# Start-up of the tensor engine: how the constant table is split over two loads, filler matmuls around the first memory transposes, and where the first waits stand

A Trainium2 kernel in raw Bass, reviewed for correctness before it was run.

## The reference

~~~python
import math
import jax, jax.numpy as jnp
from jax import lax
import numpy as np
D_MODEL = 1024
BATCH = 1
SEQ = 256
DEPTH = 2
Q_BLOCK = 128
A_HEADS = 4
A_DH = 64
A_DV = 2 * A_DH
B_HEADS = 8
B_DH = 64
B_PATTERNS = ((128, 1), (512, 4), (2048, 16))
C_HEADS = 8
C_Q_RANK = 384
C_KV_RANK = 256
C_NOPE = 64
C_ROPE = 32
C_DV = 64
ROPE_THETA = 10000.0
N_BRANCHES = 3
BRANCH_WIDTH = A_HEADS * A_DV
MEM_TOKENS = 256
X_HEADS = 4
X_DH = 64
N_GROUPS = 4
EXPERTS_PER_GROUP = 8
N_EXPERTS = N_GROUPS * EXPERTS_PER_GROUP
TOP_K = 2
D_EXPERT = 512
EXPERT_BLOCK = 128
NORM_EPS = 1e-6
COL_SIZES = (A_HEADS * 2 * A_DH, A_HEADS * 2 * A_DH, A_HEADS * A_DV,
             B_HEADS * B_DH, B_HEADS * B_DH, B_HEADS * B_DH,
             C_Q_RANK, C_KV_RANK, C_ROPE, N_BRANCHES * D_MODEL)
IN_COLS = sum(COL_SIZES)
kernel_name = 'hybrid_gated_encoder_block'
def _rms_norm(x, g):
    xf = x.astype(jnp.float32)
    y = xf * lax.rsqrt(jnp.mean(xf * xf, axis=-1, keepdims=True) + NORM_EPS)
    return (y * g.astype(jnp.float32)).astype(x.dtype)
def _to_blocks(a):
    b, s = a.shape[:2]
    a = a.reshape((b, s // Q_BLOCK, Q_BLOCK) + a.shape[2:])
    return jnp.moveaxis(a, 1, 0)
def _from_blocks(a):
    a = jnp.moveaxis(a, 0, 1)
    return a.reshape((a.shape[0], a.shape[1] * a.shape[2]) + a.shape[3:])
def _alibi_slopes(n):
    return jnp.exp2(-8.0 * jnp.arange(1, n + 1, dtype=jnp.float32) / n)
def _rope_angles(pos, dim):
    inv = ROPE_THETA ** (-jnp.arange(0, dim, 2, dtype=jnp.float32) / dim)
    return pos.astype(jnp.float32)[..., None] * inv
def _apply_rope(x, ang):
    half = x.shape[-1] // 2
    cos = jnp.cos(ang).astype(x.dtype)
    sin = jnp.sin(ang).astype(x.dtype)
    x1, x2 = x[..., :half], x[..., half:]
    return jnp.concatenate([x1 * cos - x2 * sin, x2 * cos + x1 * sin], axis=-1)
def _split_cols(proj):
    out, start = [], 0
    for n in COL_SIZES:
        out.append(proj[..., start:start + n])
        start += n
    return out
def _diff_attention(q, k, v, pos, lam, slopes):
    scale = A_DH ** -0.5
    def block(args):
        qb, pb = args
        sc = jnp.einsum('bqhcd,bkhcd->bhcqk', qb, k).astype(jnp.float32) * scale
        dist = jnp.abs(pb[:, :, None] - pos[:, None, :]).astype(jnp.float32)
        sc = sc - slopes[None, :, None, None, None] * dist[:, None, None]
        p = jax.nn.softmax(sc, axis=-1)
        attn = p[:, :, 0] - lam * p[:, :, 1]
        return jnp.einsum('bhqk,bkhd->bqhd', attn.astype(v.dtype), v)
    return _from_blocks(lax.map(block, (_to_blocks(q), _to_blocks(pos))))
def _dilated_pattern(q, k, v, slopes, window, dilation):
    b, s, h, dh = q.shape
    half = window // (2 * dilation)
    pad = half * dilation
    kp = jnp.pad(k, ((0, 0), (pad, pad), (0, 0), (0, 0)))
    vp = jnp.pad(v, ((0, 0), (pad, pad), (0, 0), (0, 0)))
    offs = (jnp.arange(2 * half + 1) - half) * dilation
    bias = -slopes[:, None] * jnp.abs(offs).astype(jnp.float32)[None, :]
    scale = dh ** -0.5
    def block(args):
        qb, t0 = args
        kpos = t0 + jnp.arange(Q_BLOCK)[:, None] + offs[None, :]
        valid = (kpos >= 0) & (kpos < s)
        kb = jnp.take(kp, kpos + pad, axis=1)
        vb = jnp.take(vp, kpos + pad, axis=1)
        sc = jnp.einsum('bqhd,bqkhd->bhqk', qb, kb).astype(jnp.float32) * scale
        sc = jnp.where(valid[None, None], sc + bias[None, :, None, :], -jnp.inf)
        lse = jax.nn.logsumexp(sc, axis=-1)
        p = jnp.exp(sc - lse[..., None])
        o = jnp.einsum('bhqk,bqkhd->bqhd', p.astype(v.dtype), vb)
        return o, jnp.swapaxes(lse, 1, 2)
    starts = jnp.arange(s // Q_BLOCK, dtype=jnp.int32) * Q_BLOCK
    o, lse = lax.map(block, (_to_blocks(q), starts))
    return _from_blocks(o), _from_blocks(lse)
def _dilated_attention(q, k, v, slopes):
    outs, lses = [], []
    for window, dilation in B_PATTERNS:
        o, l = _dilated_pattern(q, k, v, slopes, window, dilation)
        outs.append(o)
        lses.append(l)
    w = jax.nn.softmax(jnp.stack(lses), axis=0)
    return jnp.sum(w[..., None].astype(q.dtype) * jnp.stack(outs), axis=0)
def _mla_attention(cq, ckv, ckr, pos, q_norm_g, w_uq, kv_norm_g, w_ukv):
    b, s, _ = cq.shape
    q = (_rms_norm(cq, q_norm_g) @ w_uq).reshape(b, s, C_HEADS, C_NOPE + C_ROPE)
    kv = (_rms_norm(ckv, kv_norm_g) @ w_ukv).reshape(b, s, C_HEADS, C_NOPE + C_DV)
    q_nope, q_rope = q[..., :C_NOPE], q[..., C_NOPE:]
    k_nope, v = kv[..., :C_NOPE], kv[..., C_NOPE:]
    ang = _rope_angles(pos, C_ROPE)
    q_rope = _apply_rope(q_rope, ang[:, :, None, :])
    k_rope = _apply_rope(ckr, ang)
    scale = (C_NOPE + C_ROPE) ** -0.5
    def block(args):
        qn, qr = args
        sc = (jnp.einsum('bqhd,bkhd->bhqk', qn, k_nope)
              + jnp.einsum('bqhr,bkr->bhqk', qr, k_rope)).astype(jnp.float32) * scale
        p = jax.nn.softmax(sc, axis=-1)
        return jnp.einsum('bhqk,bkhd->bqhd', p.astype(v.dtype), v)
    o = _from_blocks(lax.map(block, (_to_blocks(q_nope), _to_blocks(q_rope))))
    return o.reshape(b, s, C_HEADS * C_DV)
def _cross_attention(h, m, w_xq, w_xkv, w_xo):
    b, s, _ = h.shape
    q = (h @ w_xq).reshape(b, s, X_HEADS, X_DH)
    kv = (m @ w_xkv).reshape(b, m.shape[1], 2, X_HEADS, X_DH)
    k, v = kv[:, :, 0], kv[:, :, 1]
    sc = jnp.einsum('bqhd,bkhd->bhqk', q, k).astype(jnp.float32) * (X_DH ** -0.5)
    p = jax.nn.softmax(sc, axis=-1)
    o = jnp.einsum('bhqk,bkhd->bqhd', p.astype(v.dtype), v).reshape(b, s, X_HEADS * X_DH)
    return o @ w_xo
def _hier_moe(h, w_group, b_group, w_router, b_router, w1, w3, w2):
    b, s, d = h.shape
    xt = h.reshape(-1, d)
    t = xt.shape[0]
    g_prob = jax.nn.softmax((xt @ w_group + b_group).astype(jnp.float32), axis=-1)
    p_g, g_sel = lax.top_k(g_prob, 1)
    e_logits = (xt @ w_router + b_router).astype(jnp.float32).reshape(t, N_GROUPS, EXPERTS_PER_GROUP)
    e_in = jnp.take_along_axis(e_logits, g_sel[:, :, None], axis=1)[:, 0]
    top_v, top_i = lax.top_k(e_in, TOP_K)
    gate = p_g * jax.nn.softmax(top_v, axis=-1)
    eid = (g_sel * EXPERTS_PER_GROUP + top_i).reshape(-1)
    tok = jnp.repeat(jnp.arange(t, dtype=jnp.int32), TOP_K)
    wts = gate.reshape(-1)
    n = eid.shape[0]
    order = jnp.argsort(eid)
    se, stok, sw = eid[order], tok[order], wts[order]
    counts = jnp.bincount(eid, length=N_EXPERTS)
    start = jnp.cumsum(counts) - counts
    padded = (counts + EXPERT_BLOCK - 1) // EXPERT_BLOCK * EXPERT_BLOCK
    pend = jnp.cumsum(padded)
    pstart = pend - padded
    dest = pstart[se] + (jnp.arange(n) - start[se])
    n_blocks = (n + EXPERT_BLOCK - 1) // EXPERT_BLOCK + N_EXPERTS
    rows = n_blocks * EXPERT_BLOCK
    row_tok = jnp.zeros((rows,), jnp.int32).at[dest].set(stok)
    row_w = jnp.zeros((rows,), h.dtype).at[dest].set(sw.astype(h.dtype))
    blk_e = jnp.minimum(jnp.searchsorted(pend, jnp.arange(n_blocks) * EXPERT_BLOCK, side='right'),
                        N_EXPERTS - 1)
    xr = xt[row_tok].reshape(n_blocks, EXPERT_BLOCK, d)
    def expert_block(args):
        xb, e = args
        return (jax.nn.silu(xb @ w1[e]) * (xb @ w3[e])) @ w2[e]
    yr = lax.map(expert_block, (xr, blk_e)).reshape(rows, d)
    y = jax.ops.segment_sum(yr * row_w[:, None], row_tok, num_segments=t)
    return y.reshape(b, s, d)
def setup_inputs(seed: int = 0) -> dict:
    key = jax.random.key(seed)
    ks = jax.random.split(key, 32)
    f32 = jnp.float32
    def nrm(k, shape, scale):
        return jax.random.normal(k, shape, f32) * scale
    def gain(k, shape):
        return 1.0 + 0.05 * jax.random.normal(k, shape, f32)
    L, D = DEPTH, D_MODEL
    return {
        'x': nrm(ks[0], (BATCH, SEQ, D), 1.0),
        'mem': nrm(ks[1], (BATCH, MEM_TOKENS, D), 1.0),
        'positions': jnp.broadcast_to(jnp.arange(SEQ, dtype=jnp.int32), (BATCH, SEQ)),
        'mix_norm_g': gain(ks[2], (L, D)),
        'w_in': nrm(ks[3], (L, D, IN_COLS), D ** -0.5),
        'diff_lambda': nrm(ks[4], (L, 4, A_DH), 0.1),
        'diff_subln_g': gain(ks[5], (L, A_DV)),
        'mla_q_norm_g': gain(ks[6], (L, C_Q_RANK)),
        'w_uq': nrm(ks[7], (L, C_Q_RANK, C_HEADS * (C_NOPE + C_ROPE)), C_Q_RANK ** -0.5),
        'mla_kv_norm_g': gain(ks[8], (L, C_KV_RANK)),
        'w_ukv': nrm(ks[9], (L, C_KV_RANK, C_HEADS * (C_NOPE + C_DV)), C_KV_RANK ** -0.5),
        'w_branch': nrm(ks[10], (L, N_BRANCHES, BRANCH_WIDTH, D), BRANCH_WIDTH ** -0.5),
        'w_out': nrm(ks[11], (L, D, D), D ** -0.5),
        'cross_norm_g': gain(ks[12], (L, D)),
        'mem_norm_g': gain(ks[13], (L, D)),
        'w_xq': nrm(ks[14], (L, D, X_HEADS * X_DH), D ** -0.5),
        'w_xkv': nrm(ks[15], (L, D, 2 * X_HEADS * X_DH), D ** -0.5),
        'w_xo': nrm(ks[16], (L, X_HEADS * X_DH, D), (X_HEADS * X_DH) ** -0.5),
        'ffn_norm_g': gain(ks[17], (L, D)),
        'w_group': nrm(ks[18], (L, D, N_GROUPS), D ** -0.5),
        'b_group': nrm(ks[19], (L, N_GROUPS), 0.01),
        'w_router': nrm(ks[20], (L, D, N_EXPERTS), D ** -0.5),
        'b_router': nrm(ks[21], (L, N_EXPERTS), 0.01),
        'w1': nrm(ks[22], (L, N_EXPERTS, D, D_EXPERT), D ** -0.5),
        'w3': nrm(ks[23], (L, N_EXPERTS, D, D_EXPERT), D ** -0.5),
        'w2': nrm(ks[24], (L, N_EXPERTS, D_EXPERT, D), D_EXPERT ** -0.5),
        'final_norm_g': gain(ks[25], (D,)),
    }
def reference(x, mem, positions, mix_norm_g, w_in, diff_lambda, diff_subln_g,
              mla_q_norm_g, w_uq, mla_kv_norm_g, w_ukv, w_branch, w_out,
              cross_norm_g, mem_norm_g, w_xq, w_xkv, w_xo,
              ffn_norm_g, w_group, b_group, w_router, b_router, w1, w3, w2,
              final_norm_g):
    b, s, d = x.shape
    slopes_a = _alibi_slopes(A_HEADS)
    slopes_b = _alibi_slopes(B_HEADS)
    for l in range(DEPTH):
        h = _rms_norm(x, mix_norm_g[l])
        aq, ak, av, bq, bk, bv, cq, ckv, ckr, gates = _split_cols(h @ w_in[l])
        lq = diff_lambda[l].astype(jnp.float32)
        lam_init = 0.8 - 0.6 * math.exp(-0.3 * l)
        lam = jnp.exp(jnp.sum(lq[0] * lq[1])) - jnp.exp(jnp.sum(lq[2] * lq[3])) + lam_init
        oa = _diff_attention(aq.reshape(b, s, A_HEADS, 2, A_DH), ak.reshape(b, s, A_HEADS, 2, A_DH),
                             av.reshape(b, s, A_HEADS, A_DV), positions, lam, slopes_a)
        oa = (_rms_norm(oa, diff_subln_g[l]) * (1.0 - lam_init)).reshape(b, s, BRANCH_WIDTH)
        ob = _dilated_attention(bq.reshape(b, s, B_HEADS, B_DH), bk.reshape(b, s, B_HEADS, B_DH),
                                bv.reshape(b, s, B_HEADS, B_DH), slopes_b).reshape(b, s, BRANCH_WIDTH)
        oc = _mla_attention(cq, ckv, ckr, positions, mla_q_norm_g[l], w_uq[l],
                            mla_kv_norm_g[l], w_ukv[l])
        br = jnp.einsum('bsnc,ncd->bsnd', jnp.stack([oa, ob, oc], axis=2), w_branch[l])
        g = jax.nn.sigmoid(gates.reshape(b, s, N_BRANCHES, d))
        x = x + jnp.sum(g * br, axis=2) @ w_out[l]
        x = x + _cross_attention(_rms_norm(x, cross_norm_g[l]), _rms_norm(mem, mem_norm_g[l]),
                                 w_xq[l], w_xkv[l], w_xo[l])
        x = x + _hier_moe(_rms_norm(x, ffn_norm_g[l]), w_group[l], b_group[l], w_router[l],
                          b_router[l], w1[l], w3[l], w2[l])
    return _rms_norm(x, final_norm_g)
_drawn_inputs = setup_inputs
def setup_inputs(seed=0):
    import zlib
    import numpy as np
    out = dict(_drawn_inputs(seed))
    spreads = {}
    factors = {'mla_q_norm_g': 3.007, 'mla_kv_norm_g': 2.775, 'cross_norm_g': 3.116, 'b_router': 2.749}
    for name, (base, spread) in spreads.items():
        noise = np.random.default_rng([zlib.crc32(name.encode()), seed]).standard_normal(out[name].shape)
        drawn = base * np.exp(spread * noise) if base else spread * noise
        out[name] = __import__('jax').numpy.asarray(drawn.astype(out[name].dtype))
    for name, factor in factors.items():
        out[name] = (out[name] * factor).astype(out[name].dtype)
    return out
~~~

## The kernel before

This version passed the check below.

Parts that the change does not touch are left out, as marked.

~~~python
import math
from contextlib import ExitStack
import concourse.bass as bass
from concourse import mybir
F32 = mybir.dt.float32
I32 = mybir.dt.int32
U32 = mybir.dt.uint32
ALU = mybir.AluOpType
ACT = mybir.ActivationFunctionType
AX_X = mybir.AxisListType.X
P = 128
DEPTH, D, SEQ = 2, 1024, 256
KD = D // P
TT = SEQ // P
A_HEADS, A_DH, A_DV = 4, 64, 128
B_HEADS, B_DH = 8, 64
B_PATTERNS = ((128, 1), (512, 4), (2048, 16))
C_HEADS, C_NOPE, C_ROPE, C_DV = 8, 64, 32, 64
C_Q_RANK, C_KV_RANK = 384, 256
C_DH = C_NOPE + C_ROPE
ROPE_THETA = 10000.0
X_HEADS, X_DH = 4, 64
N_BRANCHES, WIDTH = 3, 512
N_GROUPS, PER_GROUP, N_EXPERTS, D_EXPERT = 4, 8, 32, 512
EPS = 1e-6
TWO_PI = (6.28125, 0.0019350051879882812, 3.0199159795e-07)
NORM_BANKS = (3, 4, 6, 7)
SUM_BANKS = (0, 1, 2, 5)
CROSS_BANKS = (0, 1, 3, 4)
TURN_BANKS = {(1, 0): ((3, 0), (4, 0), (6, 0), (7, 0)), (1, 1): ((0, 0), (2, 0), (0, 2), (2, 2)),
              (2, 0): ((6, 0), (7, 0), (0, 0), (5, 0)), (2, 1): ((1, 0), (7, 2), (0, 2), (5, 2))}
SETUP_ANGLES = 24
ROUTE_STEPS = 26
ROOT_STEPS, HALF_ROOT_STEPS = 10, 12
ROOT_START = 0x5F3759DF
FAR = -1e30
RING = 12
SLOT = 2048
CAP = 32
QUAD = 4
QUADS = N_EXPERTS // QUAD
PASSES = SEQ // CAP
NPB = 3
ROWS_IN, ROWS_OUT = SLOT // D_EXPERT, SLOT // D
CHECK = 4
MEM_SQUARES, MEM_ROOT, MEM_TURN, MEM_KEYS, MEM_VALUES = 2, 3, 5, 6, 7
OFF_AQ, OFF_AK, OFF_AV = 0, 512, 1024
OFF_BQ, OFF_BK, OFF_BV = 1536, 2048, 2560
OFF_CQ, OFF_CKR, OFF_GATE = 3072, 3712, 3744
C_ID, C_BEFORE, C_ONES, C_SWAP, C_IOTA, C_GID, C_INV, C_LAM = 0, 128, 256, 384, 416, 449, 481, 482
C_STRIP = 488
STRIP = SEQ + P
N_CONST = C_STRIP + B_HEADS * STRIP
# ... lines 54 to 57 left out
def shape_constants():
# ... lines 59 to 65 left out
    for i in range(half):
        c[C_NOPE + half + i, C_SWAP + i] = -1.0
        c[C_NOPE + i, C_SWAP + half + i] = 1.0
    c[:, C_IOTA:C_IOTA + N_EXPERTS + 1] = np.arange(N_EXPERTS + 1)
    c[:, C_GID:C_GID + N_EXPERTS] = np.arange(N_EXPERTS) // PER_GROUP
    inv = np.float32(ROPE_THETA) ** (-np.arange(0, C_ROPE, 2, dtype=np.float32) / np.float32(C_ROPE))
    c[C_NOPE:C_DH, C_INV] = np.concatenate([inv, inv])
    for layer in range(DEPTH):
        c[:, C_LAM + layer] = lam_init(layer)
# ... lines 75 to 78 left out
    for h, s in enumerate(slopes(B_HEADS)):
        c[:, C_STRIP + h * STRIP:C_STRIP + (h + 1) * STRIP] = many - s * dist
    return c
TURNS = [("in", c) for c in range(0, OFF_BV, 256)] + [("in", c) for c in range(OFF_CQ, 3584, 256)]
TURNS += [("in_last", 3584), ("in", OFF_BV), ("in", OFF_BV + 256), ("uq", 0), ("uq", 384), ("ukv", 0)]
EARLY = 4
GATES = [(_pair, _n) for _pair in range(4) for _n in range(N_BRANCHES)]
T_GATE, T_BRANCH, LATE, PRODUCTS = {}, {}, [], []
# ... lines 87 to 100 left out
T_OUT = len(TURNS)
TURNS += [("out", (_half, _kg)) for _half in range(2) for _kg in range(2)]
EXTRA = 9
AHEAD = [KD + i for i in range(7)] + [2 * KD, 2 * KD + 1]
EMPTY = -(len(TURNS) - EXTRA) % RING
TURNS += EMPTY * [("empty", 0)]
Q_BASE = len(TURNS) - EXTRA
PER_QUAD = 2 * KD + 2 * (D_EXPERT // P)
PER_LAYER = Q_BASE + QUADS * PER_QUAD
assert PER_QUAD % RING == 0 and Q_BASE % RING == 0
JOBS = [(n, i, 1, e) for i, (n, e) in enumerate(
# ... lines 112 to 121 left out
JOB_NAMES = [j[0] for j in JOBS]
FILL = {0: ["av0"], 1: ["av1", "bq0"], 2: ["bq1"], 3: ["bk0"], 4: ["bk1"], 5: ["c0"], 6: ["c1"], 7: ["c2"],
        8: ["bv0"], 9: ["cs"], 10: ["bv1"], 11: ["cq0", "cq1"], 12: ["cq2", "cq3", "ckr"], 13: ["ck0", "ck1", "cr0"],
        14: ["cr1", "ck2"], 15: ["ck3", "cr2"], 16: ["cv0", "cr3"], 17: ["cv1"], 18: ["g0"], 19: ["as0", "as1"],
        20: ["g1"], 22: ["g2"], 24: ["g3"]}
assert JOB_NAMES[4:] == [n for i in sorted(FILL) for n in FILL[i]]
A0, B0, C0, X0, NI = 0, 8, 16, 24, 28
PRODUCED = X0 // 2 + NI - X0
OUTS = 14
SQUARES, SQUARES_AT = 10, (0, 2, 6)
TURNED, TURNED_AT = 12, (0, 4, 8)
COPIES, COPIES_AT = 10, (0, 2, 6)
ROOTS, ROOTS_AT = 2 * ROOT_STEPS + 4 * HALF_ROOT_STEPS, (0, 2 * ROOT_STEPS, 2 * ROOT_STEPS + 2 * HALF_ROOT_STEPS)
def unit(i):
    return divmod(i, 2) if i < X0 else (X0 // 2 + (i - X0) % 2, (i - X0) // 2)
LAG_T, LAG_PV, LAG_OUT = 2, 3, 4
def count_before(kind, n):
    return sum(kind(j) for j in JOBS[:n + 1])
def bass_hybrid_encoder(nc, x_in, mem_in, pos_in, mix_norm_g, w_in, diff_lambda, diff_subln_g, mla_q_norm_g,
                        w_uq, mla_kv_norm_g, w_ukv, w_branch, w_out, cross_norm_g, mem_norm_g, w_xq, w_xkv,
                        w_xo, ffn_norm_g, w_group, b_group, w_router, b_router, w1, w3, w2, final_norm_g,
                        consts, out):
    ctx = ExitStack()
    with ctx:
        def sb(name, shape, dt=F32):
            return ctx.enter_context(nc.sbuf_tensor(name, shape, dt))
        def sem(name):
            return ctx.enter_context(nc.semaphore(name))
        ring = sb("ring", [P, RING, SLOT])
        con = sb("con", [P, C_STRIP])
        shared = sb("shared", [P, B_HEADS * STRIP + 5 * SEQ])
        strips = shared[:, 0:B_HEADS * STRIP]
# ... lines 154 to 187 left out
        banks = ctx.enter_context(nc.psum_tensor("banks", [P, 8, 512], F32))
        bank = [banks[:, i, :] for i in range(8)]
        ident = con[:, C_ID:C_ID + P]
        ones = con[:, C_ONES:C_ONES + P]
        before = con[:, C_BEFORE:C_BEFORE + P]
        places = con[:, C_IOTA + 1:C_IOTA + 1 + CAP]
        h_rows = h[:, :, :].rearrange("p t (g r f) -> p t g r f", f=P, r=ROWS_IN)
        oBC = h[:, :, :].rearrange("p t (c n) -> p (t c) n", n=SEQ)
# ... lines 196 to 201 left out
        NR = N_GROUPS + N_EXPERTS
# ... lines 203 to 237 left out
        extra_in = [sem(f"extra{i}_in") for i in range(EXTRA)]
        id_in, con_in, x_in_s, pos_in_s, cols_in, lam_in = (sem(n) for n in ("id_in", "con_in", "x_arrived", "pos_in", "cols_in", "lam_in"))
        strips_in, eps_set = sem("strips_in"), sem("eps_set")
        gain_in, gain_used = sem("gain_in"), sem("gain_used")
# ... lines 242 to 290 left out
        N_MADE = sum(not j[2] for j in JOBS)
        N_COPIED = {e: sum(j[3] == e for j in JOBS) for e in ("act", "dve")}
        def wait_made(eng, l, name):
            n = JOB_NAMES.index(name)
            if JOBS[n][2]:
                wait_free(eng, l, JOBS[n][1])
            else:
                eng.wait_ge(made, l * N_MADE + count_before(lambda j: not j[2], n))
        def wait_copied(eng, l, name):
            n = JOB_NAMES.index(name)
            e = JOBS[n][3]
            eng.wait_ge(copied[e], l * N_COPIED[e] + count_before(lambda j: j[3] == e, n))
# ... lines 303 to 349 left out
            if kind == "in_last":
                return 8, 160, rows(w_in[l, :, a:a + 160])
            if kind == "uq":
                return 3, 384, rows(w_uq[l, :, a:a + 384])
            if kind == "ukv":
                return 2, 1024, rows(w_ukv[l])
            if kind in ("branch01", "branch2"):
                src = rows(w_branch[l].rearrange("n c d -> (n c) d"))
                lo, n = (0, 8) if kind == "branch01" else (8, 4)
                return n, 256, src[:, lo:lo + n, a * 256:a * 256 + 256]
            half, kg = a
            return 4, 512, rows(w_out[l])[:, 4 * kg:4 * kg + 4, half * 512:half * 512 + 512]
        def quad_source(l, q, j):
            w, rows = ((w1, ROWS_IN) if j < KD else (w3, ROWS_IN) if j < 2 * KD else (w2, ROWS_OUT))
            part, e = divmod(j % KD, QUAD)
            at = slice(part * P * rows, (part + 1) * P * rows)
            return w[l][bass.ds(q * QUAD + e, 1), at, :].rearrange("e (p r) n -> p e (r n)", r=rows)
        @block.sync
        def _(sp):
            more = sp.alloc_register("sp_more_rounds")
            sp.reg_mov(more, 0)
            sp.dma_start(con[:, 0:P], consts[:, 0:P]).then_inc(id_in, 16)
            sp.dma_start(wxk, w_xkv[0, :, 0:256].rearrange("(k p) n -> p k n", p=P)).then_inc(first_mem_w_in, 16)
            sp.dma_start(wxv, w_xkv[0, :, 256:512].rearrange("(k p) n -> p k n", p=P)).then_inc(first_mem_w_in, 16)
            def load_tables():
                sp.dma_start(con[:, P:], consts[:, P:C_STRIP]).then_inc(con_in, 16)
                sp.dma_start(posi[:, TT:TT + SEQ], pos_in[0:1, :].broadcast_to([P, SEQ])).then_inc(pos_in_s, 16)
                for t in range(TT):
                    sp.dma_start(posi[:, t:t + 1], pos_in[0, t * P:(t + 1) * P].rearrange("(p a) -> p a", a=1))\
                      .then_inc(pos_in_s, 16)
                sp.dma_start(lam_all, diff_lambda.rearrange("l a d -> (l a d)").rearrange("(a n) -> a n", a=1)
                             .broadcast_to([P, DEPTH * 4 * A_DH])).then_inc(lam_in, 16)
            def load_beside(l, i):
                src, at = quad_source(l, 0, AHEAD[i]), 0
                for part in extras[i]:
                    n = part.shape[1]
                    sp.dma_start(part.rearrange("p (k n) -> p k n", k=1), src[:, :, at:at + n]).then_inc(extra_in[i], 16)
                    at += n
            for l in range(DEPTH):
                for j, (kind, a) in enumerate(TURNS):
                    if kind == "empty":
                        continue
                    if j == 3 and l == 0:
                        load_tables()
                    if j == RING:
                        sp.wait_ge(mem_made, l * 2 + 2)
                        sp.dma_start(strips, consts[:, C_STRIP:]).then_inc(strips_in, 16)
                    if j == T_OUT:
                        sp.wait_ge(biased, l * C0 + C0)
# ... lines 399 to 456 left out
        def _(pool):
            nc.gpsimd.memset(stat[:, 8:9], EPS).then_inc(eps_set, 1)
            def load_mcol(l):
                nc.gpsimd.dma_start(mcol[:, :], mem_norm_g[l].rearrange("(c p) -> p c", p=P),
                                    allow_slow_non_contiguous=True).then_inc(mcol_in, 16)
            def load_mem(l):
                load_mcol(l)
# ... lines 464 to 469 left out
            for first, src in ((0, mla_q_norm_g), (3, mla_kv_norm_g), (5, diff_subln_g)):
                for l in range(DEPTH):
                    n = src.shape[1] // P
                    nc.gpsimd.dma_start(gcol[:, l, first:first + n], src[l].rearrange("(c p) -> p c", p=P),
                                        allow_slow_non_contiguous=True)\
                      .then_inc(cols_in, 16)
            def load_gain(g):
                nc.gpsimd.dma_start(gain[:, :], g.broadcast_to([P, D])).then_inc(gain_in, 16)
            for l in range(DEPTH):
                row = one(l)
                for n, src in enumerate((cross_norm_g, ffn_norm_g)):
                    nc.gpsimd.dma_start(xcol[:, n, :], src[l].rearrange("(c p) -> p c", p=P),
                                        allow_slow_non_contiguous=True).then_inc(xcol_in, 16)
                wait_copied(pool, l, "ckr")
                plain(pool)
# ... lines 485 to 522 left out
        def _(act):
# ... lines 524 to 559 left out
            def mem_row(l):
                act.wait_ge(mem_row_made, l + 1)
                nc.scalar.activation(mem_rstd, bank[1][:, 0:SEQ], ACT.Copy).then_inc(mem_row_copied, 1)
            def job(l, name):
                n = JOB_NAMES.index(name)
                wait_made(act, l, name)
                b = bank[n % 2][:, :]
# ... lines 567 to 629 left out
            for l in range(DEPTH):
                copy_hT(l)
                for name in ("aq0", "ak0"):
                    job(l, name)
                if l == 0:
                    act.wait_ge(setup_dve, SETUP_ANGLES)
# ... lines 636 to 667 left out
                for i in range(X0 + LAG_OUT):
# ... lines 669 to 678 left out
                    for name in FILL.get(i, []):
                        if JOBS[JOB_NAMES.index(name)][3] == "act":
                            if name == "cq0":
                                wait_copied(act, l, "cs")
                            job(l, name)
                    if i == 19:
                        wait_copied(act, l, "as1")
# ... lines 686 to 737 left out
                S = main_r
# ... lines 739 to 741 left out
                for q in range(QUADS):
# ... lines 743 to 751 left out
                    if q == CHECK:
# ... lines 753 to 755 left out
                        with act.If(over > 0):
                            with act.Fori(0, PASSES - 1) as p:
                                with act.Fori(0, QUADS) as mq:
                                    rd = act.snap(more) + p * QUADS + mq
                                    experts_round(more_r, lambda e: e.wait_ge(more_free, rd * PER_QUAD + (RING + KD)),
                                                  rd, False, True)
                            act.reg_add(more, more, (PASSES - 1) * QUADS)
                    experts_round(S, lambda e: e.wait_ge(slot_free, done_at(l, q, KD - 1)),
# ... lines 764 to 766 left out
        def _(dve):
# ... lines 768 to 772 left out
            def then(ins):
                steps[0] += 1
                ins.then_inc(setup_dve, 1)
                dve.wait_ge(setup_dve, steps[0])
            def rsqrt(tiles, row, totals, step, count):
                def at(t, c):
                    return root[:, row + t, c:c + 1]
# ... lines 780 to 784 left out
                for t in tiles:
                    nc.vector.tensor_scalar(at(t, 1), totals[:, t:t + 1], -0.5 / D, -0.5 * EPS, ALU.mult, ALU.add)\
                      .then_inc(step, 1)
                dve.wait_ge(step, count + len(tiles))
                for t in tiles:
                    nc.vector.tensor_scalar(bits(t, 2), bits(t, 0), 1, None, ALU.logical_shift_right).then_inc(step, 1)
                dve.wait_ge(step, count + 3 * len(tiles))
                for t in tiles:
                    nc.vector.tensor_scalar(bits(t, 3), bits(t, 2), -1, ROOT_START, ALU.mult, ALU.add).then_inc(step, 1)
                for i in range(3):
                    dve.wait_ge(step, count + (4 + 2 * i) * len(tiles))
                    for t in tiles:
                        nc.vector.scalar_tensor_tensor(at(t, 4), at(t, 3), at(t, 1), at(t, 3), ALU.mult, ALU.mult)\
                          .then_inc(step, 1)
                    dve.wait_ge(step, count + (5 + 2 * i) * len(tiles))
                    for t in tiles:
                        nc.vector.scalar_tensor_tensor(at(t, 3), at(t, 4), 1.5, at(t, 3), ALU.add, ALU.mult)\
                          .then_inc(step, 1)
                dve.wait_ge(step, count + len(tiles) * ROOT_STEPS)
            def half_root_start(l, n, t):
                c = l * ROOTS + ROOTS_AT[n] + t * HALF_ROOT_STEPS
# ... lines 806 to 836 left out
            def mem_root(l):
                dve.wait_ge(mem_squared, l * TT + TT)
                rsqrt(range(TT), TT, stat[:, 9:9 + TT], mem_root_step, l * (TT * ROOT_STEPS))
                for t in range(TT):
                    nc.vector.tensor_scalar(mem_diag[:, t, :], ident, root[:, TT + t, 3:4], None, ALU.mult)\
                      .then_inc(mem_diag_made, 1)
            def mem_copies(l):
# ... lines 844 to 873 left out
            r = slice(C_NOPE, C_DH)
            dve.wait_ge(id_in, 16)
            mem_copies(0)
            mem_root(0)
            norm(0)
            mem_keys(0)
            for count in (mix_sum, main_r["added"], more_r["added"]):
                dve.sem_inc(count, 1)
            def copy_hT(l):
                for g in (1, 3):
                    dve.wait_ge(turned, l * TURNED + (g + 1))
                    nc.vector.tensor_copy(hT[:, 2 * g:2 * g + 2, :], bank_n(g)).then_inc(hT_dve, 1)
            def rope(l, n, dst, src, heads):
# ... lines 887 to 892 left out
                return nc.vector.tensor_tensor(dst, dst, tmp, ALU.add)
            def job(l, name):
                n = JOB_NAMES.index(name)
                wait_made(dve, l, name)
                b = bank[n % 2][:, :]
# ... lines 898 to 927 left out
            def maxima(l, i):
# ... lines 929 to 944 left out
                if i < C0:
                    dve.wait_ge(biased, l * C0 + (i + 1))
                    src = prob[:, pb, :, :]
                top_of = nc.vector.tensor_reduce(mx[:, pb, :], src, AX_X, ALU.max, negate=True)
                if i < X0:
                    top_of.then_inc(maxed, 1)
# ... lines 951 to 1023 left out
            def set_up_tables():
                dve.wait_ge(pos_in_s, 16 * (TT + 1))
                dve.wait_ge(con_in, 16)
                dve.wait_ge(lam_in, 16)
                then(nc.vector.tensor_copy(posf[:, :], posi[:, :]))
# ... lines 1029 to 1031 left out
                ang, turns = v0[r, 0, 0:SEQ], v0[r, 0, SEQ:2 * SEQ]
                then(nc.vector.tensor_scalar(ang, posf[r, TT:], con[r, C_INV:C_INV + 1], None, ALU.mult))
                for dst, quarter in ((1, 0.0), (0, 0.25)):
                    w = angles[r, dst, :]
# ... lines 1036 to 1048 left out
            def set_up_lambda():
                dve.wait_ge(setup_act, 1)
                ex = small[:, 4:8].rearrange("p (l a) -> p l a", a=2)
                then(nc.vector.tensor_tensor(small[:, 8:10], ex[:, :, 1], ex[:, :, 0], ALU.subtract))
                then(nc.vector.tensor_tensor(lamt[:, :], small[:, 8:10], con[:, C_LAM:C_LAM + DEPTH], ALU.subtract))
            gcur, lamcur = small[:, 40:46], small[:, 46:47]
            for l in range(DEPTH):
# ... lines 1056 to 1060 left out
                for name in ("aq1", "ak1"):
                    job(l, name)
                for i in range(X0 + LAG_OUT + 1):
                    if i >= LAG_OUT and (i - LAG_OUT) % 2 == 1:
# ... lines 1065 to 1074 left out
                    for name in FILL.get(i, []):
                        if JOBS[JOB_NAMES.index(name)][3] == "dve":
                            job(l, name)
                    if i == 10:
                        dve.wait_ge(cols_in, 16 * 3 * DEPTH)
                        nc.vector.tensor_copy(gcur[:, 0:5], gcol[:, row, 0:5].rearrange("p a n -> p (a n)"))\
                          .then_inc(layer_cols, 1)
                        nc.vector.tensor_tensor(gcur[:, 5:6], gcol[:, row, 5], con[:, bass.ds(l + C_LAM + DEPTH, 1)],
                                                ALU.mult).then_inc(layer_cols, 1)
                        dve.wait_ge(layer_cols, l * 3 + 3)
# ... lines 1085 to 1182 left out
                step(*[nc.vector.max_index(topi[:, t, 0, :], top[:, t, 0, :], gpad[:, t, :]) for t in tiles])
                groups = con[:, C_GID:C_GID + N_EXPERTS].rearrange("p (a n) -> p a n", a=1).broadcast_to([P, TT, N_EXPERTS])
                step(nc.vector.tensor_tensor(rt[:, :, 0, :], groups, topi[:, :, 0, 0:1].broadcast_to([P, TT, N_EXPERTS]),
                                             ALU.not_equal))
# ... lines 1187 to 1189 left out
                step(*[nc.vector.max_index(topi[:, t, 1, :], top[:, t, 2, :], rt[:, t, 1, :]) for t in tiles])
                experts = con[:, C_IOTA:C_IOTA + N_EXPERTS].rearrange("p (a b n) -> p a b n", a=1, b=1)
                step(nc.vector.tensor_tensor(
                    rt[:, :, 2:4, :], experts.broadcast_to([P, TT, 2, N_EXPERTS]),
# ... lines 1194 to 1221 left out
                S = main_r
# ... lines 1223 to 1225 left out
                for q in range(QUADS):
# ... lines 1227 to 1234 left out
                    if q == CHECK:
# ... lines 1236 to 1239 left out
                        with dve.If(over > 0):
                            with dve.Fori(0, PASSES - 1) as p:
                                nc.vector.tensor_scalar(place[:, :, 0:N_EXPERTS], place[:, :, 0:N_EXPERTS], -float(CAP),
                                                        None, ALU.add).then_inc(shifted, 1)
                                with dve.Fori(0, QUADS) as mq:
                                    rd = dve.snap(more) + p * QUADS + mq
                                    dve.wait_ge(shifted, dve.snap(more_passes) + p + 1)
                                    experts_round(more_r, lambda e: e.wait_ge(more_free, rd * PER_QUAD + (RING + 2 * KD)),
                                                  lambda e: e.wait_ge(more_free, rd * PER_QUAD + (RING + PER_QUAD)),
                                                  rd, mq, False, True)
                            dve.reg_add(more, more, (PASSES - 1) * QUADS)
                            dve.reg_add(more_passes, more_passes, PASSES)
# ... lines 1252 to 1262 left out
                    norm(l + 1, (t,))
        @block.tensor
        def _(pe):
            more = pe.alloc_register("pe_more_rounds")
            pe.reg_mov(more, 0)
            pe.sem_inc(slot_free, RING)
            pe.sem_inc(more_free, RING)
            pe.wait_ge(id_in, 16)
            def turn_tokens(l):
                for t in range(TT):
                    pe.wait_ge(normed, l * 2 + (t + 1))
                    for g in range(4):
                        for kk in range(2):
                            k = 2 * g + kk
                            at = kk * SEQ + t * P
                            last = nc.tensor.transpose(bank[NORM_BANKS[g]][:, at:at + P], h[:, t, k * P:(k + 1) * P], ident)
                        if t == TT - 1:
                            last.then_inc(turned, 1)
            def wait_hT(l, n, count):
                pe.wait_ge(hT_act, l * COPIES + COPIES_AT[n] + count)
                pe.wait_ge(hT_dve, l * COPIES + COPIES_AT[n] + count)
            def stay_warm(count, dst):
                for _ in range(count):
                    nc.tensor.matmul(dst[:, 0:C_INV], ident, con[:, 0:C_INV], start=True, stop=True)
            def turn_half(l, n, t, hh):
                pe.wait_ge(x_added, l * 8 + (4 * (n - 1) + 2 * t + hh + 1))
                for k in range(4 * hh, 4 * hh + 4):
                    last = nc.tensor.transpose(turned_n(n, t, k), x[:, t, k * P:(k + 1) * P], ident)
                last.then_inc(turned, 1)
            def features(dst, w, cols, src, kn):
                for k in range(kn):
                    last = nc.tensor.matmul(dst, w[:, k, cols], src[:, k, :], start=k == 0, stop=k == kn - 1)
                return last
            def tokens(dst, w, src, t, kn):
                for k in range(kn):
                    last = nc.tensor.matmul(dst, src[:, k, t * P:(t + 1) * P], w[:, k], start=k == 0, stop=k == kn - 1)
                return last
            def job(l, name):
                n = JOB_NAMES.index(name)
                turn, frees = JOBS[n][1:3]
                if n >= 2:
                    wait_copied(pe, l, JOB_NAMES[n - 2])
                if turn is not None:
                    wait_turn(pe, l, turn)
                b = bank[n % 2]
# ... lines 1308 to 1330 left out
                        at = (2 * int(i) + j) % 4 * C_DH
                        last = features(b[0:C_DH, j * SEQ:(j + 1) * SEQ], w, slice(at, at + C_DH), cT, 3)
                elif kind == "ck" and name != "ckr":
                    w = slot_k(turn, 2, 1024)
                    for j in range(2):
                        at = (2 * int(i) + j) * (C_NOPE + C_DV)
                        last = features(b[0:C_NOPE, j * SEQ:(j + 1) * SEQ], w, slice(at, at + C_NOPE), cT[:, 3:5, :], 2)
                elif kind == "cv":
                    w = slot_k(turn, 2, 1024).rearrange("p k (h n) -> p k h n", h=C_HEADS)[:, :, :, C_NOPE:]
                    last = tokens(b[:, :].rearrange("p (h n) -> p h n", h=C_HEADS), w, cT[:, 3:5, :], int(i), 2)
                elif kind == "cr":
                    wait_copied(pe, l, "cq" + i)
                    last = nc.tensor.matmul(b[C_NOPE:C_DH, :], con[0:C_DH, C_SWAP:C_SWAP + C_ROPE],
                                            q0[0:C_DH, 2 * int(i):2 * int(i) + 2, :], start=True, stop=True)
                elif name == "ckr":
                    last = nc.tensor.matmul(b[C_NOPE:C_DH, 0:SEQ], con[0:C_DH, C_SWAP:C_SWAP + C_ROPE],
                                            kc[0:C_DH, 0, :], start=True, stop=True)
                elif kind == "as":
                    pe.wait_ge(a_squared, l + 1)
                    last = nc.tensor.matmul(b[:, :], ones, wide[:, 2 * int(i):2 * int(i) + 2, :], start=True, stop=True)
                last.then_inc(slot_free if frees else made, 1)
            def mem_turn(l):
                for t in range(TT):
                    pe.wait_ge(mem_tile_in[t], l * 16 + 16)
                    for g in range(4):
                        for kk in range(2):
                            k = 2 * g + kk
                            at = kk * SEQ + t * P
                            last = nc.tensor.transpose(bank[NORM_BANKS[g]][:, at:at + P],
                                                       memx[:, t, k * P:(k + 1) * P], ident)
                        if t == TT - 1:
                            last.then_inc(mem_turned, 1)
            def mem_turn_copied(l):
                pe.wait_ge(memT_act, l * 2 + 2)
                pe.wait_ge(memT_dve, l * 2 + 2)
            def mem_keys(l):
                if l == 0:
                    pe.wait_ge(first_mem_w_in, 16)
                else:
                    pe.wait_ge(mem_w_in, l * 32)
                features(bank[0][:, 0:SEQ], wxk, slice(0, P), memT, KD)
                pe.wait_ge(mem_diag_made, l * TT + TT)
                for t in range(TT):
                    last = nc.tensor.matmul(bank[1][:, t * P:(t + 1) * P], ones, mem_diag[:, t, :], start=True, stop=True)
                last.then_inc(mem_row_made, 1)
                features(bank[0][:, SEQ:2 * SEQ], wxk, slice(P, 2 * P), memT, KD).then_inc(mem_made, 1)
# ... lines 1377 to 1383 left out
            def scores(l, i):
# ... lines 1385 to 1397 left out
                for j in range(2):
                    if C0 <= i < X0:
                        hd = 2 * (u - 8) + j
                        last = nc.tensor.matmul(dst[:, j, :], q0[0:C_DH, hd, qs], kc[0:C_DH, hd, :], start=True, stop=True)
                    else:
                        q, k, c = (q0, ka, u) if i < B0 else (q1, kb, u - 4) if i < C0 else (q1, kx, u - 12)
                        rows = slice(64 * j, 64 * j + 64)
                        last = nc.tensor.matmul(dst[:, j, :], q[rows, c, qs], k[rows, c, :], start=True, stop=True)
                last.then_inc(scored, 1)
            def turn_probs(l, i):
# ... lines 1408 to 1410 left out
                for j in range(1 if i < B0 else 2):
                    for c in range(TT):
                        at = (2 * j + c) * P
                        last = nc.tensor.transpose(turn_bank(i)[:, at:at + P], prob[:, i % NPB, j, c * P:(c + 1) * P], ident)
                last.then_inc(probs_turned, 1)
            def products(l, u):
# ... lines 1417 to 1453 left out
            def experts_round(S, wait, free, rd, look, extras_in=None, gather_rest=None, at_w3=None, at_look=None, last_group=QUAD):
# ... lines 1455 to 1492 left out
                for t in range(TT):
                    last = nc.tensor.transpose(bank[5][:, t * P:(t + 1) * P], selw[:, t, :], ident)
                last.then_inc(S["selw_turned"], 1)
                pe.wait_ge(S["hidden_made"], rd + 1)
                for k in range(4):
                    last = nc.tensor.transpose(bank[4][:, k * P:(k + 1) * P],
                                               hidden_rows[:, k // ROWS_OUT, k % ROWS_OUT, :], ident)
                last.then_inc(S["hidden_turned"], 1)
                pe.wait_ge(S["hiddenT_copied"], rd + 1)
                def combine(half):
                    pe.wait_ge(S["y_act"] if half == 0 else S["y_dve"], rd + 1)
                    for t in range(TT):
                        if half:
                            pe.wait_ge(S["added"], rd * 4 + (t + 2))
                        nc.tensor.matmul(bank[(5, 2)[t]][:, :], selwT[:, t * P:(t + 1) * P],
                                         yexp[:, half * 512:half * 512 + 512], start=True, stop=True)\
                          .then_inc(S["combined"], 1)
                for part in range(2):
                    n = last_group if part == 1 else QUAD
                    for first in range(0, QUAD, n):
                        ws = {e: weights(2 * KD + part * QUAD + e) for e in range(first, first + n)}
                        for half in range(2):
                            for r in range(ROWS_OUT):
                                k = part * ROWS_OUT + r
                                for e in range(first, first + n):
                                    last = nc.tensor.matmul(bank[6 + half][e * CAP:(e + 1) * CAP, :],
                                                            hiddenT[:, k, e * CAP:(e + 1) * CAP],
                                                            ws[e](2 * r + half), start=k == 0, stop=k == 3)
                            if part == 1 and half == 0 and first + n == QUAD:
                                last.then_inc(S["y_made"], 1)
                        last.then_inc(free, n - sum(beside_ring(2 * KD + part * QUAD + e) for e in range(first, first + n)))
                pe.wait_ge(S["selwT_copied"], rd + 1)
                combine(0)
                combine(1)
            mem_turn(0)
            mem_turn_copied(0)
            pe.wait_ge(con_in, 16)
            mem_keys(0)
            for l in range(DEPTH):
                turn_tokens(l)
                if l == 0:
                    mem_values(0)
                wait_hT(l, 0, 2)
                pe.wait_ge(kx_copied, l + 1)
                pe.wait_ge(vx_copied, l + 1)
                for name in JOB_NAMES[0:4]:
                    job(l, name)
                for i in range(X0 + LAG_PV):
                    if i < X0:
                        scores(l, i)
                    for name in FILL.get(i, []):
                        job(l, name)
                    if LAG_T <= i < X0 + LAG_T:
                        turn_probs(l, i - LAG_T)
                    if i >= LAG_PV and (i - LAG_PV) % 2 == 1:
                        products(l, (i - LAG_PV) // 2)
                pe.wait_ge(out_copied, l * OUTS + 12)
                pe.wait_ge(a_normed, l + 1)
                for name in ("as1", f"g{EARLY - 2}", f"g{EARLY - 1}"):
                    wait_copied(pe, l, name)
                srcs = (oa, oBC[:, 0:4, :], oBC[:, 4:8, :])
                for g, (what, pair, n) in enumerate(PRODUCTS):
                    if g >= 8:
                        old, op, on = PRODUCTS[g - 8]
                        if old == "gate":
                            pe.wait_ge(gate_exp, l * len(LATE) + (LATE.index((op, on)) + 1))
                        else:
                            pe.wait_ge(mixed, l * 12 + (3 * op + on + 1))
                    turn = T_GATE[pair, n] if what == "gate" else T_BRANCH[pair, n]
# ... lines 1562 to 1633 left out
                turn_half(l, 2, 0, 0)
                pe.wait_ge(out_copied, l * OUTS + 14)
                turn_half(l, 2, 0, 1)
                cross_out(1, 0)
                cross_out(1, 1)
                def route(t, hh):
                    for k in range(4 * hh, 4 * hh + 4):
                        last = nc.tensor.matmul(bank[2][:, t * 64:t * 64 + 36], hT[:, k, t * P:(t + 1) * P], router_w[:, k, :],
                                                start=k == 0, stop=k == KD - 1)
                    if hh == 1:
                        last.then_inc(logits_made, 1)
                wait_hT(l, 2, 2)
                turn_half(l, 2, 1, 0)
                pe.wait_ge(router_in, l * 64 + 64)
                route(0, 0)
                turn_half(l, 2, 1, 1)
                route(0, 1)
                wait_hT(l, 2, 3)
                route(1, 0)
                wait_hT(l, 2, 4)
                route(1, 1)
                stay_warm(4, bank[3])
                pe.wait_ge(chosen_s, l + 1)
                b = bank[1]
                nc.tensor.matmul(b[:, 0:32], before, chosen[:, 0, :], start=True, stop=True)
                nc.tensor.matmul(b[:, 32:64], ones, chosen[:, 0, :], start=True, stop=False)
                nc.tensor.matmul(b[:, 32:64], before, chosen[:, 1, :], start=False, stop=True).then_inc(ranked, 1)
                nc.tensor.matmul(bank[4][:, 0:32], ones, chosen[:, 0, :], start=True, stop=False)
                nc.tensor.matmul(bank[4][:, 0:32], ones, chosen[:, 1, :], start=False, stop=True).then_inc(counted, 1)
                S = main_r
                pe.wait_ge(h_made, l * 2 + 2)
                gather(S, l * QUADS + 1, (0,))
                for q in range(QUADS):
                    if q == MEM_TURN and l < DEPTH - 1:
                        mem_turn(l + 1)
                    if q == MEM_KEYS and l < DEPTH - 1:
                        pe.wait_ge(S["xt_act"], l * QUADS + q + 1)
                        pe.wait_ge(S["xt_dve"], l * QUADS + q + 1)
                        mem_keys(l + 1)
                    if q == MEM_VALUES and l < DEPTH - 1:
                        pe.wait_ge(S["xt_dve"], l * QUADS + q + 1)
                        mem_values(l + 1)
                    if q == CHECK:
# ... lines 1677 to 1702 left out
_INS = ["x", "mem", "positions", "mix_norm_g", "w_in", "diff_lambda", "diff_subln_g", "mla_q_norm_g", "w_uq",
        "mla_kv_norm_g", "w_ukv", "w_branch", "w_out", "cross_norm_g", "mem_norm_g", "w_xq", "w_xkv", "w_xo",
        "ffn_norm_g", "w_group", "b_group", "w_router", "b_router", "w1", "w3", "w2", "final_norm_g"]
def kernel(**inputs):
# ... lines 1707 to 1711 left out
    for name in _INS:
        a = np.ascontiguousarray(inputs[name])
        arrays[f"in_{name}_dram"] = a
        args.append(nc.dram_tensor(f"in_{name}_dram", a.shape, mybir.dt.from_np(a.dtype), kind="ExternalInput").ap())
    c = shape_constants()
    arrays["consts_dram"] = c
    args.append(nc.dram_tensor("consts_dram", c.shape, F32, kind="ExternalInput").ap())
    args.append(nc.dram_tensor("out_dram", (1, SEQ, D), F32, kind="ExternalOutput").ap())
# ... lines 1720 to 1723 left out
~~~

## The change

The change gets the tensor engine started and clocked up sooner. The first constant load now carries the identity, the "before" triangle and the ones block together, so the first memory-key product no longer waits for the second table load. Filler matmuls into an idle PSUM bank keep the array busy while the memory tiles arrive and their transposes are copied out. The first projection of each layer also starts before the cross-attention values have left PSUM, and the wait for the remaining constants moves to just before the attention loop.

~~~diff
--- before.py
+++ after.py
@@ -367,13 +367,13 @@
         @block.sync
         def _(sp):
             more = sp.alloc_register("sp_more_rounds")
             sp.reg_mov(more, 0)
-            sp.dma_start(con[:, 0:P], consts[:, 0:P]).then_inc(id_in, 16)
+            sp.dma_start(con[:, 0:C_SWAP], consts[:, 0:C_SWAP]).then_inc(id_in, 16)
             sp.dma_start(wxk, w_xkv[0, :, 0:256].rearrange("(k p) n -> p k n", p=P)).then_inc(first_mem_w_in, 16)
             sp.dma_start(wxv, w_xkv[0, :, 256:512].rearrange("(k p) n -> p k n", p=P)).then_inc(first_mem_w_in, 16)
             def load_tables():
-                sp.dma_start(con[:, P:], consts[:, P:C_STRIP]).then_inc(con_in, 16)
+                sp.dma_start(con[:, C_SWAP:], consts[:, C_SWAP:C_STRIP]).then_inc(con_in, 16)
                 sp.dma_start(posi[:, TT:TT + SEQ], pos_in[0:1, :].broadcast_to([P, SEQ])).then_inc(pos_in_s, 16)
                 for t in range(TT):
                     sp.dma_start(posi[:, t:t + 1], pos_in[0, t * P:(t + 1) * P].rearrange("(p a) -> p a", a=1))\
                       .then_inc(pos_in_s, 16)
@@ -1280,11 +1280,11 @@
                             last.then_inc(turned, 1)
             def wait_hT(l, n, count):
                 pe.wait_ge(hT_act, l * COPIES + COPIES_AT[n] + count)
                 pe.wait_ge(hT_dve, l * COPIES + COPIES_AT[n] + count)
-            def stay_warm(count, dst):
+            def stay_warm(count, dst, n):
                 for _ in range(count):
-                    nc.tensor.matmul(dst[:, 0:C_INV], ident, con[:, 0:C_INV], start=True, stop=True)
+                    nc.tensor.matmul(dst[:, 0:n], ident, con[:, 0:n], start=True, stop=True)
             def turn_half(l, n, t, hh):
                 pe.wait_ge(x_added, l * 8 + (4 * (n - 1) + 2 * t + hh + 1))
                 for k in range(4 * hh, 4 * hh + 4):
                     last = nc.tensor.transpose(turned_n(n, t, k), x[:, t, k * P:(k + 1) * P], ident)
@@ -1348,10 +1348,12 @@
                 elif kind == "as":
                     pe.wait_ge(a_squared, l + 1)
                     last = nc.tensor.matmul(b[:, :], ones, wide[:, 2 * int(i):2 * int(i) + 2, :], start=True, stop=True)
                 last.then_inc(slot_free if frees else made, 1)
-            def mem_turn(l):
+            def mem_turn(l, warm=0):
                 for t in range(TT):
+                    if t == 1 and warm:
+                        stay_warm(warm, bank[2], C_SWAP)
                     pe.wait_ge(mem_tile_in[t], l * 16 + 16)
                     for g in range(4):
                         for kk in range(2):
                             k = 2 * g + kk
@@ -1523,21 +1525,25 @@
                         last.then_inc(free, n - sum(beside_ring(2 * KD + part * QUAD + e) for e in range(first, first + n)))
                 pe.wait_ge(S["selwT_copied"], rd + 1)
                 combine(0)
                 combine(1)
-            mem_turn(0)
+            stay_warm(1, bank[2], C_SWAP)
+            mem_turn(0, 1)
+            stay_warm(2, bank[2], C_SWAP)
             mem_turn_copied(0)
-            pe.wait_ge(con_in, 16)
             mem_keys(0)
             for l in range(DEPTH):
                 turn_tokens(l)
                 if l == 0:
                     mem_values(0)
                 wait_hT(l, 0, 2)
                 pe.wait_ge(kx_copied, l + 1)
+                job(l, JOB_NAMES[0])
                 pe.wait_ge(vx_copied, l + 1)
-                for name in JOB_NAMES[0:4]:
+                for name in JOB_NAMES[1:4]:
                     job(l, name)
+                if l == 0:
+                    pe.wait_ge(con_in, 16)
                 for i in range(X0 + LAG_PV):
                     if i < X0:
                         scores(l, i)
                     for name in FILL.get(i, []):
@@ -1651,9 +1657,9 @@
                 wait_hT(l, 2, 3)
                 route(1, 0)
                 wait_hT(l, 2, 4)
                 route(1, 1)
-                stay_warm(4, bank[3])
+                stay_warm(4, bank[3], C_INV)
                 pe.wait_ge(chosen_s, l + 1)
                 b = bank[1]
                 nc.tensor.matmul(b[:, 0:32], before, chosen[:, 0, :], start=True, stop=True)
                 nc.tensor.matmul(b[:, 32:64], ones, chosen[:, 0, :], start=True, stop=False)
~~~

## The check

The check is the build for the chip, then a run in the instruction-level simulator with its race detector on. The run must end, and the outputs must be finite and agree with the reference within bounds. The ways it can end:

A. it passes
B. a data race: two accesses to the same memory (SBUF, PSUM or DRAM) that nothing orders, a PSUM bank conflict among them
C. a semaphore race: a wait that different increments can meet, or an increment or clear that is not ordered with a wait and can change what the wait sees
D. deadlock or hang: instructions wait on each other for ever, whether the build finds the cycle, the simulator stops, or the run times out
E. NaN or inf turns up in an output or on the way
F. wrong values: finite, but they differ from the reference by more than the check allows
G. a read of memory that was never written or still holds another tile's data, or an access out of bounds
H. the build refuses the kernel: no space, an operand or instruction that the hardware rules do not allow, or a check of the builder such as low-precision accumulation
I. the chip stops the program with an error

## The review, before the run

**Split of `con`.** The first load covers columns 0:384, which hold `ident` (0), `before` (128) and `ones` (256). The second covers 384:488, which holds swap, iota, group ids, `C_INV` and lambda. Together they fill `[P, C_STRIP]` with no gap or overlap. Each semaphore still gets one DMA and 16 increments, and every visible wait is for 16.

**Readers of the moved columns.** `ones` and `before` are now guarded by `id_in`.
- PE waits `pe.wait_ge(id_in, 16)` before anything else, so `ones` in `mem_keys(0)` is covered without `con_in`.
- DVE also waits `id_in` before its first work.
- An engine holding only `con_in` while reading `ones` or `before` would now be the case to look for. No such reader is visible on ACT or Pool.

**Readers of columns from 384 on.**
- PE reads `C_SWAP` in `ckr` (step 12) and the `cr` jobs (steps 13 to 16), after the moved `pe.wait_ge(con_in, 16)`.
- The first four jobs are the aq/ak projections, which should read only ring slots and `hT`.
- The transposes of `mem_turn` and `turn_tokens` read only `ident`. `mem_values` should need only `wxv` and `memT`.
- DVE has its own `con_in` wait in `set_up_tables`.
- The old `stay_warm(4, bank[3], C_INV)` reads 0:481, long after both waits.

**Early fillers.** They read `con[:, 0:384]`, exactly the first load. Output is 384 fp32, 1536 of a bank's 2048 bytes. Each has `start=True, stop=True`, and no accumulation group is open in bank 2.

**Bank 2 at start-up.** The memory transposes use `NORM_BANKS` (3, 4, 6, 7) and `mem_keys` uses 0 and 1. A later PE write to bank 2 follows in PE order. The danger would be ACT putting discarded squares there. A contiguous 1024-wide result needs two adjacent banks, and both neighbours of bank 2 are in use during this phase, so that is unlikely. Nobody reads the filler result. Layer 0 calls `mem_turn(l + 1)` with `warm=0`, so bank 2 is untouched by fillers during the expert rounds, where `combine` uses it.

**First job before `vx_copied`.** Job 0 writes bank 0 (`bank[n % 2]`).
- The keys lie in bank 0, and the `kx_copied` wait stays in front of job 0.
- Job 1 writes bank 1 and still waits for `vx_copied`. The move is unsafe only if the values lie in bank 0.
- `mem_values` is not shown. If it wrote bank 0, it would have to wait for the keys' copy itself, making the explicit `kx_copied` wait redundant.
- In the expert rounds `mem_keys` waits for both `xt_act` and `xt_dve`, but `mem_values` only for `xt_dve`. That fits one bank, read by DVE: bank 1, by the pattern of the other split copies.
- In layer 1, `wait_hT(l, 0, 2)` also stands in front, after the new normalisation, so the old round's use of bank 0 should be finished.

**Deadlock.** SP issues `load_tables` at `j == 3`, inside the 12 initially free slots and before its `mem_made` wait at `j == RING`. The later `con_in` wait can therefore be met. Job 0 needs neither `vx_copied` nor another job's copy. Increments to `made`, `slot_free` and `mem_made` keep their number and order on PE.

**Signature.** `stay_warm` gained a required third argument, and every shown call passes it. A forgotten call in an omitted part would stop the build.

**Numerics.** No value used in the result changes. Fillers yield finite constants that are discarded.

**Least trust:** moving job 0 ahead of `vx_copied`, because the bank of `mem_values` is inferred. Next is bank 2 during start-up.

Chances: A 91%, B 4%, C 0.5%, D 1%, E 0.3%, F 0.7%, G 1%, H 1.3%, I 0.2%.

Forecast: A.

## The result

The version failed with a semaphore race.

~~~text
SemaphoreRace: PE (I-4842) waits for semaphore $136 first_mem_w_in >= 16, which can be met by SP (I-54) (incremented it to 16) and also by SP (I-55) (incremented it to 32): on hardware the wait may pass after either.
~~~

## Why

**The fault.** Two loads share one semaphore, and one wait asks for only half of the total. SP issues:

- `sp.dma_start(wxk, ...).then_inc(first_mem_w_in, 16)`
- `sp.dma_start(wxv, ...).then_inc(first_mem_w_in, 16)`

Nothing on SP waits between them, so both can be in flight together and the full total is 32. In `mem_keys(0)` the tensor engine executes `pe.wait_ge(first_mem_w_in, 16)` and then multiplies by `wxk`. A count of 16 is meant to stand for "`wxk` has arrived", but the second load's increment can supply it too. The tool says this in numbers: SP I-54 takes the semaphore to 16, SP I-55 takes it to 32, and the wait for 16 may pass after either. The two loads and that wait are the only visible uses of the semaphore.

**Why it appears now.** None of those three lines was changed, and the earlier version passed. What changed is the road to the wait. Before, PE ran `mem_turn_copied(0)`, then `pe.wait_ge(con_in, 16)`, then `mem_keys(0)`. The `con_in` load is issued by `load_tables()` at `j == 3`, on the same SP queue and after both weight loads. Passing it put PE behind that later load, which was apparently enough for the checker.

The change deletes that wait and puts `pe.wait_ge(con_in, 16)` after the first four jobs. PE now comes to the wait with `id_in`, `mem_tile_in`, `memT_act` and `memT_dve` behind it. `id_in` belongs to a load issued before both weight loads. As far as the lines printed show, none of the others depends on `wxv` having arrived. The removed wait had two tasks: it guarded the columns of `con`, and, as far as the check went, it separated this ambiguous wait from the two loads. Loading `ones` with the first table replaced only the first task.

**What has no part in it.** The new argument of `stay_warm` and moving job 0 ahead of `vx_copied` do not touch this semaphore. The column split only made the deletion look possible. The fillers and the larger first load alter timing but add no increment and no wait on it.

**Repair (not run).** In `mem_keys`, for `l == 0`, write `pe.wait_ge(first_mem_w_in, 32)`. Only both loads together reach 32, so this cures the fault rather than silencing the check. The kernel already waits for full totals over several loads elsewhere, for example `dve.wait_ge(pos_in_s, 16 * (TT + 1))`. The cost is that the keys also wait for `wxv`. A separate semaphore for `wxk` would keep the early start, but any wait on the old one in the lines left out, `mem_values` among them, would have to follow. Putting the `con_in` wait back should restore what the check accepted before, but it leaves the weak threshold in place and gives up the gain.

**Not settled.** The message does not state the rule by which the checker accepted the earlier version. It might treat loads of one queue as finishing in order, or look at whether both increments were still outstanding when the wait ran. The run ended at this message, so it does not show whether the rest of the change is sound.

## On a chip

Yes, it could do harm. The Trainium skill's page "DMA: Bandwidth & Descriptors" says that each load raises its semaphore in parts as its DMA engines finish, and that with two loads in flight on one semaphore a wait for the first sixteen can pass while part of the first load is still stale, as was observed on trn2. Here the key product could then multiply by parts of `wxk` that have not landed, giving wrong keys with no error; no chip run of this kernel is shown. By the same page, loads from one issuing engine need not complete in the order of issue.

## The review in hindsight

The gap opens beside "so `ones` in `mem_keys(0)` is covered without `con_in`." That statement is right, but the review treated the removed wait as a guard of the `con` columns alone. It did not ask what else that wait placed behind PE, nor which wait would now be the first real gate for `wxk`.

The count check, "Each semaphore still gets one DMA and 16 increments, and every visible wait is for 16", covered the two constant loads and stopped there. The next two lines on SP both increment `first_mem_w_in` by 16, and `mem_keys` waits for 16. Adding the increments (32) and comparing them with the threshold (16) would have shown a wait that two loads can meet, with no wait between the loads on SP. All three lines were printed.

The review put its distrust in PSUM banks and the `vx_copied` move, and gave C 0.5%. It never mentions `first_mem_w_in`. That these lines were unchanged and had passed is no protection, because the wait in front of them had been taken away.

## What to carry to other kernels

When a wait is removed or moved later, list everything issued before its producer, not only the data it names, because an ambiguous wait that follows it may have passed the check only for that reason; on a chip the order of issue on one queue does not by itself give the order of completion. Then recheck every wait that follows, including unchanged ones. For each semaphore with several DMAs in flight, add up the increments: a wait for less than the total does not say which load arrived, so wait for the total or give each load its own semaphore.
